# A change to a kernel

A Trainium2 kernel in raw Bass. Each change is traced through the code before it is run; then its result is given, and at the end why.

## The inputs

From the reference program:

~~~python
D_MODEL = 1024
BATCH = 1
SEQ = 512
DEPTH = 1
DEC_BATCH = 8
DEC_SEQ = 8
PAST_LEN = 2048
PAGE_SIZE = 128
HEAD_DIM = 64
MIX_WIDTH = D_MODEL
WIDTH_A = MIX_WIDTH // 2
WIDTH_B = MIX_WIDTH - WIDTH_A
N_HEADS_A = WIDTH_A // HEAD_DIM
N_HEADS_B = WIDTH_B // (2 * HEAD_DIM)
DILATED_CFG = ((128, 1), (512, 4), (2048, 16))
WIN_MAX = 2048
D_FF = 256 * math.ceil(8 * D_MODEL / 3 / 256)
CONV_W = 3
ROPE_THETA = 10000.0
Q_BLOCK = 128
EPS = 1e-5
DEEPNORM_ALPHA = (2 * DEPTH) ** 0.25
DEEPNORM_BETA = (8 * DEPTH) ** -0.25
kernel_name = 'dilated_diffattn_convffn_hybrid_step'
~~~

The reference program's inputs, by name, type and shape:

~~~text
x_prompt: float32 [1, 512, 1024]
x_sample: float32 [8, 8, 1024]
cache_win_k: float32 [1, 8, 2048, 8, 64]
cache_win_v: float32 [1, 8, 2048, 8, 64]
cache_k: float32 [1, 160, 128, 4, 128]
cache_v: float32 [1, 160, 128, 4, 128]
state_conv: float32 [1, 8, 2, 5632]
page_table: int32 [8, 16]
c_prompt: float32 [1, 1024]
c_sample: float32 [8, 1024]
w_ada: float32 [1, 1024, 6144]
b_ada: float32 [1, 6144]
w_in: float32 [1, 1024, 3072]
w_o: float32 [1, 1024, 1024]
lambda_q1: float32 [1, 64]
lambda_k1: float32 [1, 64]
lambda_q2: float32 [1, 64]
lambda_k2: float32 [1, 64]
subln_g: float32 [1, 128]
ln1_g: float32 [1, 1024]
ln1_b: float32 [1, 1024]
w_up: float32 [1, 1024, 5632]
b_up: float32 [1, 5632]
w_conv: float32 [1, 3, 5632]
b_conv: float32 [1, 5632]
w_down: float32 [1, 2816, 1024]
b_down: float32 [1, 1024]
ln2_g: float32 [1, 1024]
ln2_b: float32 [1, 1024]
~~~

## The kernel

This version passes the check below. Parts that the changes do not touch are left out, as marked.

~~~python
from contextlib import ExitStack
import concourse.bass as bass
from concourse import mybir
P = 128
F32 = mybir.dt.float32
F32R = mybir.dt.float32r
I32 = mybir.dt.int32
ALU = mybir.AluOpType
ACT = mybir.ActivationFunctionType
AX_X = mybir.AxisListType.X
D = 1024
KT_D = D // P
SEQ = 512
TP = SEQ // P
DB, DS = 8, 8
NS = DB * DS
NT = SEQ + NS
HALF_NT = NT // 2
PAST = 2048
PAGE = 128
N_PAGES = PAST // PAGE
WID = 512
MAPS = 8
DFF = 2816
FT = DFF // P
CH = 512
N_SLOTS = 4
SLOT = KT_D * CH
NEG = 3.0e38
BIG = 1.0e30
EPS = 1e-5
ALPHA = 2.0 ** 0.25
LAM_INIT = 0.2
C = 1 + DB
A_TILES = 10
B_TILES = N_PAGES
CHUNKS = [("ada", i) for i in range(4)] + [("in", i) for i in range(6)] \
    + [("o", i) for i in range(2)] + [("up", i) for i in range(11)] + [("down", i) for i in range(6)]
SLOT_OF = [0, 1, 2, 3] + [0, 1] * 3 + [i % 2 for i in range(19)]
CHUNK_AT = {c: i for i, c in enumerate(CHUNKS)}
def loads_of_slot(n):
    return sum(SLOT_OF[i] == SLOT_OF[n] for i in range(n + 1))
def chunk_before(n):
    return max((i for i in range(n) if SLOT_OF[i] == SLOT_OF[n]), default=None)
FIRST_LATE = CHUNK_AT[("o", 0)]
PIECES = [(n, k) for n in range(FIRST_LATE, len(CHUNKS)) for k in range(0, 6 if CHUNKS[n] in (("down", 2), ("down", 5)) else 8, 2)]
LATE_UNIT = {4: 3, 5: 6, 6: 10, 7: 13, 8: 16, 9: 20, 10: 23, 11: 26}
COPY_UNIT = {1: (0, "k"), 4: (0, "v"), 8: (1, "k"), 11: (1, "v"), 14: (2, "k"), 18: (2, "v"), 21: (3, "k"), 24: (3, "v")}
UP0 = range(8, 12)
def piece_count(q):
    return q + 1 - sum(p <= q for p in UP0)
def first_piece(n):
    return min(q for q, (c, k) in enumerate(PIECES) if c == n)
def build(nc, a, o, spill):
    ctx = ExitStack()
    with ctx:
        def sb(name, shape, dt=F32):
            return ctx.enter_context(nc.sbuf_tensor(name, shape, dt))
        def sem(name):
            return ctx.enter_context(nc.semaphore(name))
        wide = [ctx.enter_context(nc.psum_tensor(f"wide{i}", [P, 1024], F32)) for i in range(4)]
        def bk(i):
            return wide[i // 2][:, 512 * (i % 2):512 * (i % 2) + 512]
        shared = (("ring", [P, N_SLOTS * SLOT]), ("x_sb", [P, TP + 1, D]), ("ht", [P, KT_D, NT]), ("room", [P, 19712]))
        with ExitStack() as once:
            ring, x_sb, ht, room = (once.enter_context(nc.sbuf_tensor(name, shape, F32)) for name, shape in shared)
# ... lines 67 to 96 left out
        def slot(i, t=ring):
            return t[:, i * SLOT:(i + 1) * SLOT].rearrange("p (k n) -> p k n", k=KT_D)
        def part(t, at, n):
            return t[:, at:at + n]
        def pair_of(n, k, cols=slice(0, CH)):
            high = slot(2 if n < FIRST_LATE else 2 + SLOT_OF[n], ring_r)
            return high[:, k, cols], slot(SLOT_OF[n], ring_r)[:, k, cols]
# ... lines 104 to 109 left out
        def mod_s(ch):
            return (mod_early if ch < 4 else mod_late)[:, ch % 2, :]
# ... lines 112 to 131 left out
        NK, NV = 3, 4
# ... lines 133 to 172 left out
        NG_BUF = 6
# ... lines 174 to 178 left out
        def conv_out(i):
            return mix[0:18, 0:CH] if i % 2 == 0 else mix[0:18, 1536:1536 + CH]
# ... lines 181 to 285 left out
        spilled_last = sem("x1_last_tile_spilled")
        up0_high = sem("up0_high")
        up0_dve, up0_pool = sem("up0_rest_dve"), sem("up0_rest_pool")
        x1_back = sem("x1_reloaded")
        win_high = sem("w_in_high")
        win_pool = sem("w_in_rest_pool")
        win_dve = sem("w_in_rest_dve")
        win_free = sem("w_in_slice_used")
        wl_high = sem("late_weights_high")
        wl_rest = sem("late_weights_rest")
        wo_high = sem("w_o_high")
        ht_hi = sem("ht_high")
        ht_rest = sem("ht_rest_dve")
        ht_rest_p = sem("ht_rest_pool")
        mt_rest = sem("mt_rest")
        mt_hi = sem("mixed_high")
        g_split = sem("gated_split")
        g_used = sem("gated_used")
        n2_var, n2_rt, n2_fac = sem("norm2_variance"), sem("norm2_root"), sem("norm2_factors")
        n2_scaled, n2_w = sem("norm2_scaled"), sem("norm2_weighted")
        y_last = sem("y_sample_ready")
        st_done = sem("sample_tile_of_h2")
        copied = sem("window_copied")
        pb_s, pb_min, pb_exp = sem("pb_scores"), sem("pb_masked"), sem("pb_exp")
        pb_t, pb_pt, pb_pv, pb_o = sem("pb_transposed"), sem("pb_pt_copied"), sem("pb_pv"), sem("pb_out_taken")
        sa_ph = sem("sa_pt_copied_act")
        mt_a = sem("mixed_taken_act")
        block = ctx.enter_context(nc.Block())
        WO_TILES = [0, 1, TP, 2, 3]
        st_after = {1: [0, 1], 2: [2, 3], **{j: [j + 1] for j in range(3, 10)}}
        units = [(s, t) for s in range(6) for t in range(TP + 1)]
        rope_units = [n for n, (s, t) in enumerate(units) if s in (0, 1, 3, 4)]
        v_units = [n for n, (s, t) in enumerate(units) if s in (2, 5)]
        tr_units = [n for n in rope_units if not (units[n][0] in (1, 4) and units[n][1] == TP)]
        pa = [(0, n, qb) for n in range(8) for qb in range(4)] \
            + [(1, 2 * h + c, qb) for h in range(4) for qb in range(4) for c in range(2)]
        NU = 16
        pb = pa[NU:]
        PER = len(pb) // (2 * DB)
        sa = [(m, b) for b in range(DB) for m in range(2)]
        groups = {0: [4, 4, 2], 1: [4, 4, 4, 4]}
        NG = [sum(len(groups[m]) for m, b in sa[:w]) for w in range(17)]
        def d_units(n):
            return sum(k in rope_units for k in range(n + 1))
        def a_units(n):
            return sum(k in v_units for k in range(n + 1))
        last_t, last_store, n_stored = [], [], [0] * 4
        user = [None] * 4
        for r, n in enumerate(rope_units):
            sec, t = units[n]
            last_t.append(None if user[r % 4] is None else tr_units.index(user[r % 4]) + 1)
            last_store.append(n_stored[r % 4])
            if not (sec in (1, 4) and t == TP):
                user[r % 4] = n
                n_stored[r % 4] += sec in (1, 4)
        def ht_high_count(phase, k):
            return 9 * phase + (6 if k is None else k + 1 if k < 5 else k + 2)
        def up_bank(k):
            return wide[k % 3][:, :].rearrange("p (h t) -> p h t", h=2)[:, :, 0:HALF_NT]
        def slot_count(n):
            return 16 * sum(2 if CHUNKS[i][0] == "up" else 1 for i in range(n + 1) if SLOT_OF[i] == SLOT_OF[n])
        def k_count(m, w, g):
            G = NG[w] + g
            return 64 * (G // NK + 1)
        def v_count(m, w, g):
            G = NG[w] + g
            return 64 * (G // NV + 1)
        flat_k = {0: a["cache_win_k"][0], 1: a["cache_k"][0]}
        flat_v = {0: a["cache_win_v"][0], 1: a["cache_v"][0]}
        def values_by_act(w, g):
            return sa[w][0] == 1 and g >= 2
        def load_key_tail(eng, w):
            G = NG[w] + 2
            ks = G % NK
            if G >= NK:
                eng.wait_ge(kg_t, G - NK + 1)
            win_k = flat_k[0][sa[w][1]].rearrange("(g r) h d -> g r (h d)", r=16)
            for i in range(4):
                eng.dma_start(kraw[ks][32 * i:32 * i + 32, 0:2, :], win_k[96:128, 8 + i:16:4, :]).then_inc(kg_in[ks], 16)
        def load_new_keys(eng, w):
            m, b = sa[w]
            eng.dma_start(kn[0:DS, :], k_s[DS * b:DS * b + DS, m, :]).then_inc(kn_in, 16)
        def load_new_values(eng, w):
            m, b = sa[w]
            eng.dma_start(vn[0:DS, :], v_s[DS * b:DS * b + DS, m, :]).then_inc(vn_in, 16)
        def page_numbers(eng, b, g):
            at = N_PAGES * b + 4 * g
            _, numbers = nc.values_load_multi_w_load_instructions(pages[0:1, at:at + 4], engines=[eng.engine],
                                                                  min_val=0, max_val=a["cache_k"].shape[1] - 1)
            return numbers
        def load_values(eng, w, g):
            m, b = sa[w]
            win_v = flat_v[0][b].rearrange("(g r) h d -> g r (h d)", r=16)
            G = NG[w] + g
            vs = G % NV
            if G >= NV:
                eng.wait_ge(sa_vg, G - NV + 1)
            if m == 0 and g < 2:
                for t in range(4):
                    eng.dma_start(vg[vs][t:P:4, :, :],
                                  win_v[:, 4 * g + t, :].rearrange("(i m) f -> m i f", i=4)).then_inc(vg_in[vs], 16)
            elif m == 0:
                for t in range(2):
                    eng.dma_start(vg[vs][t:P:4, :, :],
                                  win_v[96:128, 8 + 4 * t:12 + 4 * t, :]).then_inc(vg_in[vs], 32)
            else:
                for t, pg in enumerate(page_numbers(eng, b, g)):
                    eng.dma_start(vg[vs][t:P:4, :, :],
                                  flat_v[1][bass.ds(pg, 1)].rearrange("a (i m) h d -> m (a i) (h d)", i=4))\
                        .then_inc(vg_in[vs], 16)
        @block.sync
        def _(sp):
            def load_chunk(n):
                kind, i = CHUNKS[n]
                if (prev := chunk_before(n)) is not None and CHUNKS[prev][0] == "down":
                    half, kg = divmod(CHUNKS[prev][1], 3)
                    sp.wait_ge(g_used, FT * half + min(FT, 8 * kg + 8))
                elif prev is not None:
                    sp.wait_ge(w_used, prev + 1)
                s = w_in_slot[SLOT_OF[n]]
                dst = slot(SLOT_OF[n])
                src = a[{"ada": "w_ada", "in": "w_in", "o": "w_o", "up": "w_up", "down": "w_down"}[kind]][0]
                src = src.rearrange("(k p) n -> p k n", p=P)
                if kind == "up":
                    for g in range(2):
                        sp.dma_start(dst[:, :, 256 * g:256 * g + 256],
                                     src[:, :, DFF * g + 256 * i:DFF * g + 256 * i + 256]).then_inc(s, 16)
                elif kind == "down":
                    half, kg = divmod(i, 3)
                    nk = min(8, FT - 8 * kg)
                    sp.dma_start(dst[:, 0:nk, :], src[:, 8 * kg:8 * kg + nk, CH * half:CH * half + CH]).then_inc(s, 16)
                else:
                    sp.dma_start(dst, src[:, :, CH * i:CH * i + CH]).then_inc(s, 16)
            sp.dma_start(ident[:, :], a["ident"]).then_inc(c_in, 16)
            sp.dma_start(c_r[0:1, :], a["c_prompt"]).then_inc(c_in, 16)
            sp.dma_start(c_r[1:C, :], a["c_sample"]).then_inc(c_in, 16)
            load_chunk(0)
            rows = lambda name: a[name].rearrange("l (r d) -> (l r) d", d=P)
            conv = a["w_conv"].rearrange("l j (r d) -> (l j) r d", d=P)
            sp.dma_start(vec_r[0:48, 0, :], rows("b_ada")).then_inc(early, 16)
            sp.dma_start(vec_r[48:92, 0, :], rows("b_up")).then_inc(early, 16)
# ... lines 427 to 446 left out
            def load_late(ch):
                if ch > 4:
                    sp.wait_ge(ada_mm, ch)
                src = a["w_ada"][0].rearrange("(k p) n -> p k n", p=P)
                sp.dma_start(late, src[:, :, CH * ch:CH * ch + CH]).then_inc(late_in, 16)
            def move_window(i, names=(("cache_win_k", "wks"), ("cache_win_v", "wvs"))):
                for name, dst in names:
                    sp.dma_start(o[dst][0, i, 0:PAST - DS], a[name][0, i, DS:PAST]).then_inc(copied, 16)
            def flat(ap):
                return ap.rearrange("t h d -> t (h d)")
            load_late(4)
            n_rope = n_v = 0
            for n, (s, t) in enumerate(units):
                kb_rows = slice(P * t, P * t + P)
                if s in (0, 3):
                    n_rope += 1
                elif s in (1, 4):
                    m = s // 3
                    sp.wait_ge(rope_ok, n_rope + 1)
                    if t < TP:
                        st = n_rope % 4
                        dst = flat((o["wkp"] if m == 0 else o["kkp"])[0, 0])[kb_rows, :]
                        sp.dma_start(dst, stage[:, st, :]).then_inc(stg[st], 16)
                    else:
                        if m == 0:
                            for b in range(DB):
                                sp.dma_start(flat(o["wks"][0, b])[PAST - DS:PAST, :],
                                             k_s[DS * b:DS * b + DS, 0, :]).then_inc(out_sem, 16)
                        else:
                            sp.dma_start(o["kks"][0].rearrange("b s h d -> (b s) (h d)"), k_s[:, 1, :]).then_inc(out_sem, 16)
                    n_rope += 1
                else:
                    m = s // 3
                    n_v += 1
                    sp.wait_ge(pj_a, n_v)
                    if t < TP:
                        dst = flat((o["wvp"] if m == 0 else o["kvp"])[0, 0])[kb_rows, :]
                        sp.dma_start(dst, vp[:, t, m, :]).then_inc(out_sem, 16)
                    elif m == 0:
                        for b in range(DB):
                            sp.dma_start(flat(o["wvs"][0, b])[PAST - DS:PAST, :],
                                         v_s[DS * b:DS * b + DS, 0, :]).then_inc(out_sem, 16)
                    else:
                        sp.dma_start(o["kvs"][0].rearrange("b s h d -> (b s) (h d)"), v_s[:, 1, :]).then_inc(out_sem, 16)
                if t == TP:
                    if s < 4:
                        load_chunk(6 + s)
                for ch, at in LATE_UNIT.items():
                    if at == n and ch < 11:
                        load_late(ch + 1)
                if n in COPY_UNIT:
                    i, which = COPY_UNIT[n]
                    move_window(i, (("cache_win_k", "wks") if which == "k" else ("cache_win_v", "wvs"),))
            sp.wait_ge(page_in, 16)
            sp.wait_ge(w_used, CHUNK_AT[("in", 4)] + 1)
            def load_keys(w, g):
                m, b = sa[w]
                G = NG[w] + g
                ks = G % NK
                if G >= NK:
                    sp.wait_ge(kg_t, G - NK + 1)
                if m == 0:
                    win_k = flat_k[0][b].rearrange("(g r) h d -> g r (h d)", r=16)
                    sp.dma_start(kraw[ks][:, :, :], win_k[:, 4 * g:4 * g + 4, :]).then_inc(kg_in[ks], 64)
                else:
                    for t, pg in enumerate(page_numbers(sp, b, g)):
                        sp.dma_start(kraw[ks][:, t, :], flat_k[1][bass.ds(pg, 1)].rearrange("a p h d -> (a p) (h d)"))\
                            .then_inc(kg_in[ks], 16)
            load_keys(0, 0)
            load_keys(0, 1)
            sp.wait_ge(w_used, CHUNK_AT[("in", 5)] + 1)
            sp.wait_ge(ada_mm, 12)
            load_key_tail(sp, 0)
            for w in range(1, len(sa) + 1):
                here = len(groups[sa[w][0]]) if w < len(sa) else 0
                if here:
                    load_keys(w, 0)
                    load_keys(w, 1)
                load_values(sp, w - 1, 0)
                if here == 4:
                    load_keys(w, 2)
                load_values(sp, w - 1, 1)
                if here == 4:
                    load_keys(w, 3)
                if sa[w - 1][0] == 0:
                    load_values(sp, w - 1, 2)
                if here:
                    sp.wait_ge(kn_t, w)
                    load_new_keys(sp, w)
                if w >= 2:
                    sp.wait_ge(sa_pv, w - 1)
                    load_new_values(sp, w - 1)
            sp.wait_ge(sa_s, len(sa))
            for n in range(FIRST_LATE, FIRST_LATE + 2):
                load_chunk(n)
            sp.wait_ge(sa_pv, len(sa))
            sp.dma_start(x_sb[:, 0:TP, :], a["x_prompt"][0].rearrange("(t p) d -> p t d", p=P)).then_inc(x_back, 16)
            sp.dma_start(x_sb[0:NS, TP, :], a["x_sample"].rearrange("b s d -> (b s) d")).then_inc(x_back, 16)
            sp.wait_ge(sa_fin, 2)
            for i, name in enumerate(("ln1_g", "ln1_b")):
                sp.dma_start(ln1[:, i, :], a[name].to_broadcast([P, D])).then_inc(ln_in, 16)
            sp.dma_start(st_r, a["state_conv"][0].rearrange("b j f -> (b j) f")).then_inc(st_in, 16)
            for i, t in enumerate(WO_TILES):
                if i == TP:
                    load_chunk(FIRST_LATE + 2)
                sp.wait_ge(x1_ok, i + 1)
                rows = P if t < TP else NS
                sp.dma_start(spill[P * t:P * t + rows, :], x_sb[0:rows, t, :]).then_inc(spilled if i < TP else spilled_last, 16)
            load_chunk(FIRST_LATE + 3)
            sp.wait_ge(st_mm, 11)
            for i, name in enumerate(("b_down", "ln2_g", "ln2_b")):
                sp.dma_start(ln2[:, i, :], a[name].to_broadcast([P, D])).then_inc(ln2_in, 16)
            for n in range(FIRST_LATE + 4, FIRST_LATE + 13):
                load_chunk(n)
                if n < FIRST_LATE + 12:
                    i = n - FIRST_LATE - 4
                    move_window(4 + i // 2, ((("cache_win_k", "wks"), ("cache_win_v", "wvs"))[i % 2],))
            load_chunk(FIRST_LATE + 13)
            sp.wait_ge(spilled, 16 * TP)
            sp.wait_ge(spilled_last, 16)
            sp.wait_ge(up_mm, 2 * FT)
            sp.dma_start(x_sb[:, 0:TP, :], spill[0:SEQ, :].rearrange("(t p) d -> p t d", p=P)).then_inc(x1_back, 16)
            sp.dma_start(x_sb[0:NS, TP, :], spill[SEQ:NT, :]).then_inc(x1_back, 16)
            load_chunk(FIRST_LATE + 14)
            for i in range(11):
                if i in (4, 8):
                    load_chunk(FIRST_LATE + 14 + i // 4)
                sp.wait_ge(us_a, i + 1)
                sp.dma_start(o["cp"][0, 0][:, CH * i:CH * i + CH], conv_out(i)[0:2, :]).then_inc(conv_st[i % 2], 16)
                sp.dma_start(o["cs"][0].rearrange("b j f -> (b j) f")[:, CH * i:CH * i + CH],
                             conv_out(i)[2:18, :]).then_inc(conv_st[i % 2], 16)
            for n in range(FIRST_LATE + 17, len(CHUNKS)):
                load_chunk(n)
            for t in range(TP + 1):
                if t < TP:
                    sp.wait_ge(y_out, t + 1)
                    sp.dma_start(o["yp"][0, P * t:P * t + P, :], x_sb[:, t, :]).then_inc(stored, 16)
                else:
                    sp.wait_ge(y_last, 1)
                    sp.dma_start(o["ys"].rearrange("b s d -> (b s) d"), x_sb[0:NS, t, :]).then_inc(stored, 16)
            sp.wait_ge(stored, 16 * (TP + 1))
            sp.wait_ge(conv_st[0], 32 * 6)
            sp.wait_ge(conv_st[1], 32 * 5)
            sp.wait_ge(copied, 16 * 2 * DB)
            sp.wait_ge(out_sem, 16 * (TP * 2 + 2 * DB + 2))
            for st in range(4):
                sp.wait_ge(stg[st], 16 * n_stored[st])
        @block.gpsimd
        def _(pool):
            nc.gpsimd.memset(p_tail[:, :, :], 0.0).then_inc(tail_zero, 1)
            nc.gpsimd.memset(small[:, :], 0.0).then_inc(new_zero, 1)
            pool.wait_ge(new_zero, 1)
            def rest_of_ht(phase):
                if phase == 1:
                    for i in (1, 3):
                        pool.wait_ge(up0_high, i + 1)
                        n, kk = PIECES[UP0[i]]
                        high, rest = pair_of(n, slice(kk, kk + 2))
                        nc.gpsimd.tensor_tensor(rest, slot(SLOT_OF[n])[:, kk:kk + 2, :], high.bitcast(F32), ALU.subtract)\
                            .then_inc(up0_pool, 1)
                for k in range(1, KT_D, 2):
                    pool.wait_ge(ht_hi, ht_high_count(phase, k))
                    nc.gpsimd.tensor_tensor(ht_r[:, k, 0:SEQ], ht[:, k, 0:SEQ], ht_high_r[:, k, 0:SEQ].bitcast(F32),
                                            ALU.subtract).then_inc(ht_rest_p, 1)
            jobs = [(n, "rope", r) for r, n in enumerate(rope_units)]
            jobs += [(5 * c - 1.4, "split", c) for c in range(6)]
            for _, what, r in sorted(jobs):
# ... lines 614 to 626 left out
                s, t = units[rope_units[r]]
                sample_k = s in (1, 4) and t == TP
                pool.wait_ge(pj_d, r + 1)
                if not sample_k and r >= 4:
                    if (prev := last_t[r]) is not None:
                        pool.wait_ge(qk_t, prev)
# ... lines 633 to 644 left out
            pool.wait_ge(qk_d, len(tr_units) - 2 * TP)
            for w, (m, b) in enumerate(sa):
                if w >= 2:
                    pool.wait_ge(sa_s, w - 1)
# ... lines 649 to 652 left out
            def rest_of_piece(q):
                n, k = PIECES[q]
                if q < 8:
                    pool.wait_ge(wo_high, q + 1)
                else:
                    pool.wait_ge(wl_high, piece_count(q) - 8)
                w = slot(SLOT_OF[n])[:, k:k + 2, :]
                high, rest = pair_of(n, slice(k, k + 2))
                nc.gpsimd.tensor_tensor(rest, w, high.bitcast(F32), ALU.subtract).then_inc(wl_rest, 1)
# ... lines 662 to 684 left out
        def _(act):
# ... lines 686 to 689 left out
            def high_of_ht(phase, mm, by_dve, by_act, shift, scale, bank):
# ... lines 691 to 696 left out
                for f in range(1, KT_D, 2):
                    if phase == 0 and f == 5:
                        act.wait_ge(ada_ok, 4)
                        n = CHUNK_AT[("in", 0)]
# ... lines 701 to 723 left out
            for n, (s, t) in enumerate(units):
                if n in v_units:
                    jobs.append((n, "v", n))
                if n in tr_units and s in (0, 3) and t < TP:
                    jobs.append((n + 2.5, "q", n))
            for _, what, n in sorted(jobs):
# ... lines 730 to 755 left out
            def probs_b(y):
                u = NU + y
                act.wait_ge(pb_min, y + 1)
                if y >= 2:
                    act.wait_ge(pb_t, y - 1)
                w = P * (pb[y][2] + 1)
                nc.scalar.activation(p_b[:, y % 2, 0:w], s_m[:, y % 2, 0:w], ACT.Exp, bias=mn[:, u:u + 1], scale=-1.0,
                                     accum_out=rs[:, u:u + 1]).then_inc(pb_exp, 1)
            def copy_b(y):
                act.wait_ge(pb_t, y + 1)
                if y >= 2:
                    act.wait_ge(pb_pv, y - 1)
                w = P * (pb[y][2] + 1)
                nc.scalar.activation(pt_b[:, y % 2, 0:w], bk(6)[:, 0:w], ACT.Copy).then_inc(pb_pt, 1)
            def take_out(w):
                act.wait_ge(sa_pv, w + 1)
                nc.scalar.activation(o_s[:, w, :], bk(4)[:, 0:P], ACT.Copy).then_inc(sa_o, 1)
            act.wait_ge(tail_zero, 1)
            for w, (m, b) in enumerate(sa):
                n = 32 * sum(groups[m])
                act.wait_ge(sa_min, w + 1)
                for h in range(2):
# ... lines 778 to 788 left out
                    nc.scalar.activation(p_s[:, h, n:n + 32], sm_n[:, h, :], ACT.Exp, bias=blk_o[:, h:h + 1], scale=-1.0,
                                         accum_out=rs_n[:, h, w:w + 1]).then_inc(sa_exp, 1)
                if w + 1 < len(sa) and sa[w + 1][0] == 0:
                    load_key_tail(act, w + 1)
                if w:
# ... lines 794 to 796 left out
                if values_by_act(w, 2):
                    load_values(act, w, 2)
                probs_b(PER * w)
                if w:
                    copy_b(PER * w - 1)
                act.wait_ge(sa_t, 2 * w + 2)
                if w >= 1:
                    act.wait_ge(sa_pv, w)
                full = P * len(groups[m])
                nc.scalar.activation(pt_s[:, 1, 0:full], bk(3)[:, 0:full], ACT.Copy).then_inc(sa_ph, 1)
                if values_by_act(w, 3):
                    load_values(act, w, 3)
                probs_b(PER * w + 1)
                copy_b(PER * w)
            probs_b(len(pb) - 1)
            copy_b(len(pb) - 2)
            take_out(len(sa) - 1)
            copy_b(len(pb) - 1)
            act.wait_ge(rms_sq, 1)
            nc.scalar.activation(rms[:, 1, :], rms[:, 0, :], ACT.Sqrt).then_inc(rms_rt, 1)
            def high_of_wo(q):
                n, k = PIECES[q]
                act.wait_ge(w_in_slot[SLOT_OF[n]], slot_count(n))
                nc.scalar.activation(pair_of(n, slice(k, k + 2))[0], slot(SLOT_OF[n])[:, k:k + 2, :], ACT.Copy).then_inc(wo_high, 1)
# ... lines 821 to 870 left out
            def scale_norm(t):
                rows = P if t < TP else NS
                act.wait_ge(n2_fac, t + 1)
                x = x_sb[0:rows, t, :]
                nc.scalar.activation(x, x, ACT.Identity, bias=mv2[0:rows, t, 4:5], scale=mv2[0:rows, t, 3:4]).then_inc(n2_scaled, 1)
# ... lines 876 to 881 left out
        def _(dve):
            steps = [0]
            def then(ins):
                steps[0] += 1
                ins.then_inc(dve_seq, 1)
                dve.wait_ge(dve_seq, steps[0])
# ... lines 888 to 909 left out
            def ada_rows(ch):
                dve.wait_ge(ada_mm, ch + 1)
                if ch >= 2:
                    dve.wait_ge(ada_tt, ch - 1)
                nc.vector.tensor_copy(mod_s(ch), bk(6)).then_inc(ada_ms, 1)
            def ada_sum(ch):
                dve.wait_ge(ada_tt, ch + 1)
                nc.vector.tensor_tensor(mod_t[:, 4 * ch:4 * ch + 4, :],
                                        bk(7)[:, 0:64].rearrange("p (c r) -> p c r", c=4)[:, :, 0:C],
                                        bada[:, 4 * ch:4 * ch + 4][:, :, None].to_broadcast([P, 4, C]), ALU.add)\
                    .then_inc(ada_ok, 1)
            def high_of_piece(q):
                n, k = PIECES[q]
                dve.wait_ge(w_in_slot[SLOT_OF[n]], slot_count(n))
                nc.vector.tensor_copy(pair_of(n, slice(k, k + 2))[0], slot(SLOT_OF[n])[:, k:k + 2, :]).then_inc(wl_high, 1)
            def modulate_sample(mm, done, shift, scale, bank):
                dve.wait_ge(mm, 1)
                src = bank.rearrange("p (f b s) -> p f b s", f=KT_D, b=DB)
                dst = ht[:, :, SEQ:NT].rearrange("p f (b s) -> p f b s", b=DB)
                col = lambda at: mod_t[:, at:at + 8, 1:C][:, :, :, None].to_broadcast([P, KT_D, DB, DS])
                then(nc.vector.tensor_tensor(dst, src, col(scale), ALU.mult))
                nc.vector.tensor_tensor(dst, dst, col(shift), ALU.add).then_inc(done, 1)
            def modulate(mm, done, shift, scale, bank, tiles=range(0, KT_D, 2)):
                for f in tiles:
                    dve.wait_ge(mm, f + 2)
                    nc.vector.tensor_scalar(ht[:, f, 0:SEQ], bank(f), mod_t[:, scale + f, 0:1],
                                            mod_t[:, shift + f, 0:1], ALU.mult, ALU.add).then_inc(done, 1)
            def rest_of_ht(phase, f):
                dve.wait_ge(ht_hi, ht_high_count(phase, f))
                at, cols = (slice(0, KT_D), slice(SEQ, NT)) if f is None else (f, slice(0, SEQ))
                nc.vector.tensor_tensor(ht_r[:, at, cols], ht[:, at, cols], ht_high_r[:, at, cols].bitcast(F32),
                                        ALU.subtract).then_inc(ht_rest, 1)
            def split_in(c, k):
                n = CHUNK_AT[("in", c)]
                if c == 0 and k % 2 == 0:
                    return
                if k == (c == 0):
# ... lines 947 to 973 left out
            jobs = [(n, "rope", n) for n in rope_units]
            jobs += [(n + 2.5, "t", n) for n in tr_units if not (units[n][0] in (0, 3) and units[n][1] < TP)]
            jobs += [(5 * c - 1.4, "split", c) for c in range(1, 6)]
            jobs += [(n - 0.5, "late_rows", ch) for ch, n in LATE_UNIT.items()]
# ... lines 978 to 1018 left out
            def turn_keys(w, g, tiles=None):
                m, b = sa[w]
                G = NG[w] + g
                dve.wait_ge(kg_in[G % NK], k_count(m, w, g))
                if G >= NK:
                    dve.wait_ge(sa_g, G - NK + 1)
                for t in tiles or range(groups[m][g]):
                    last = nc.vector.transpose(ktg[:, G % NK, :, 32 * t:32 * t + 32],
                                               kraw[G % NK][:, t, :].rearrange("p (g d) -> p g d", d=32))
                if t == groups[m][g] - 1:
                    last.then_inc(kg_t, 1)
            dve.wait_ge(tables, 16 * 8)
# ... lines 1031 to 1064 left out
            def mask_b(y):
                w = P * (pb[y][2] + 1)
                dve.wait_ge(pb_s, y + 1)
                if y >= 2:
                    dve.wait_ge(pb_exp, y - 1)
                else:
                    dve.wait_ge(pa_exp, NU)
                nc.vector.tensor_tensor_reduce(out=s_m[:, y % 2, 0:w], in0=bk(5)[:, 0:w], in1=maskt[:, pb[y][0], SEQ - w:SEQ],
                                               scale=1.0, scalar=NEG, op0=ALU.add, op1=ALU.min,
                                               accum_out=mn[:, NU + y:NU + y + 1]).then_inc(pb_min, 1)
# ... lines 1075 to 1095 left out
            def turn_new(w):
                dve.wait_ge(kn_in, 16 * (w + 1))
                if w >= 1:
                    dve.wait_ge(sa_s, w)
                nc.vector.transpose(ktn[0:32, :, :], kn[0:32, :].rearrange("p (g d) -> p g d", d=32))\
                    .then_inc(kn_t, 1)
            for g in range(2, len(groups[0])):
                turn_keys(0, g)
            dve.wait_ge(new_zero, 3)
            turn_new(0)
            for w, (m, b) in enumerate(sa):
                n = 32 * sum(groups[m])
                dve.wait_ge(sa_s, w + 1)
                if w >= 1:
# ... lines 1110 to 1126 left out
                nc.vector.transpose(blk_o, blk_r).then_inc(sa_min, 1)
                last_g = len(groups[sa[w + 1][0]]) if w + 1 < len(sa) else 0
                if last_g:
                    turn_keys(w + 1, 0)
# ... lines 1131 to 1136 left out
                if w:
                    out_b(PER * w - 2)
                full = P * len(groups[m])
                dve.wait_ge(sa_t, 2 * w + 1)
                if w >= 1:
# ... lines 1142 to 1179 left out
            def split_mixed(f):
                dve.wait_ge(mt_a, f + 1)
                high = mt_high_r[:, f, 0:SEQ]
                then(nc.vector.tensor_copy(high, ht[:, f, 0:SEQ]))
                nc.vector.tensor_tensor(ht_r[:, f, 0:SEQ], ht[:, f, 0:SEQ], high.bitcast(F32), ALU.subtract).then_inc(mt_rest, 1)
# ... lines 1185 to 1187 left out
            jbq = lambda ap: ap.rearrange("p (j b q) -> p j b q", b=DB, j=4)
            dve.wait_ge(sa_pv, len(sa))
            nc.vector.tensor_copy(tok(0), bjq(bk(1)[:, 0:256])).then_inc(sa_fin, 1)
            then(nc.vector.tensor_copy(jbq(ob_t), bjq(bk(2)[:, 0:256])))
# ... lines 1192 to 1206 left out
            def norm(t, rows, g_row, b_row, k):
                x = x_sb[0:rows, t, :]
                for h in range(2):
                    then(nc.vector.bn_stats(stat[0:rows, h, :], x[:, 512 * h:512 * h + 512]))
                then(nc.vector.bn_aggr(mv[0:rows, 0:2], stat[0:rows, :, :].rearrange("p h s -> p (h s)")))
                nc.vector.tensor_scalar(mv[0:rows, 1:2], mv[0:rows, 1:2], EPS, None, ALU.add).then_inc(n_var, 1)
                dve.wait_ge(n_rt, k + 1)
                then(nc.vector.reciprocal(mv[0:rows, 3:4], mv[0:rows, 2:3]))
                then(nc.vector.tensor_scalar(x, x, mv[0:rows, 0:1], mv[0:rows, 3:4], ALU.subtract, ALU.mult))
                then(nc.vector.tensor_tensor(x, x, g_row[0:rows], ALU.mult))
                return nc.vector.tensor_tensor(x, x, b_row[0:rows], ALU.add)
# ... lines 1218 to 1249 left out
            def split_gated(z):
                f, b = z % FT, z % NG_BUF
                if z >= NG_BUF:
                    dve.wait_ge(g_used, z - NG_BUF + 1)
                then(nc.vector.tensor_copy(g_high_r[:, b, :], gt[:, f, :]))
                nc.vector.tensor_tensor(g_rest_r[b], gt[:, f, :], g_high_r[:, b, :].bitcast(F32), ALU.subtract)\
                    .then_inc(g_split, 1)
# ... lines 1257 to 1279 left out
            def add_half(half, t):
                rows, kind = (P, 0) if t < TP else (NS, 1)
                cols = slice(CH * half, CH * half + CH)
                j = (TP + 1) * half + t
                dve.wait_ge(dn_mm, j + 1)
                nc.vector.tensor_tensor(y3[0:rows], bk(j % 8)[0:rows], gate2[0:rows, kind, cols], ALU.mult).then_inc(dn_d, 1)
                dve.wait_ge(dn_d, j + 1)
                x = x_sb[0:rows, t, cols]
                then(nc.vector.tensor_tensor(x, x, y3[0:rows], ALU.add))
                then(nc.vector.bn_stats(stat2[0:rows, t, half, :], x))
# ... lines 1290 to 1321 left out
            def weight_norm(t):
                rows = P if t < TP else NS
                x = x_sb[0:rows, t, :]
                dve.wait_ge(n2_scaled, t + 1)
                nc.vector.tensor_tensor(x, x, ln2[0:rows, 1, :], ALU.mult).then_inc(n2_w, 1)
# ... lines 1327 to 1344 left out
        def _(pe):
            def landed(n):
                pe.wait_ge(w_in_slot[SLOT_OF[n]], slot_count(n))
# ... lines 1348 to 1368 left out
            def ada_sum(ch):
                pe.wait_ge(ada_mm, ch + 1)
                pe.wait_ge(ada_ms, ch + 1)
                if ch < 4:
                    pe.sem_inc(w_used, 1)
                if ch:
                    pe.wait_ge(ada_ok, ch)
                for c in range(4):
                    last = nc.tensor.matmul(bk(7)[:, 16 * c:16 * c + C], mod_s(ch)[:, P * c:P * c + P], sum9[:, :],
                                            start=True, stop=True)
                last.then_inc(ada_tt, 1)
            pe.wait_ge(bank6_zero, 1)
            pe.wait_ge(c_cp, 1)
            def turn_sample(mm, bank):
                for f in range(KT_D):
                    last = nc.tensor.transpose(bank[:, NS * f:NS * f + NS], x_sb[0:NS, TP, P * f:P * f + P], ident[0:NS, 0:NS])
                last.then_inc(mm, 1)
            def turn_tile(bank, t, f):
                return nc.tensor.transpose(bank[:, P * t:P * t + P], x_sb[:, t, P * f:P * f + P], ident[:, :])
# ... lines 1388 to 1408 left out
            def product(out, left, right, first, last):
                nc.tensor.matmul(out, left[0], right[0], start=first, stop=False)
                nc.tensor.matmul(out, left[0], right[1], start=False, stop=False)
                return nc.tensor.matmul(out, left[1], right[0], start=False, stop=last)
            for n in range(len(units) + 3):
                for c, at in LATE_UNIT.items():
# ... lines 1415 to 1418 left out
                if n < len(units):
# ... lines 1420 to 1427 left out
                    for k in range(KT_D):
                        if t == 0:
                            if k % 2 == 0:
                                pe.wait_ge(win_pool, 4 * s + k // 2 + 1)
                            else:
                                pe.wait_ge(win_dve, 4 * s + k // 2 + 1)
                        if n == 0 and k % 2 == 0:
                            pe.wait_ge(ht_rest, k // 2 + 1)
                        elif n == 0:
# ... lines 1437 to 1440 left out
                        last = product(bk(n % 4)[0:rows, :], (ht_high_r[:, k, cols], ht_r[:, k, cols]),
                                       pair_of(ch, k), k == 0, k == KT_D - 1)
                        if t == TP and k < KT_D - 1:
                            last.then_inc(win_free, 1)
                    last.then_inc(pj_mm, 1)
# ... lines 1446 to 1449 left out
                if (n - 2) in tr_units:
# ... lines 1451 to 1454 left out
                    if k >= 2:
                        s2, t2 = units[tr_units[k - 2]]
                        by_act = [x for x in tr_units[:k - 1] if units[x][0] in (0, 3) and units[x][1] < TP]
                        if s2 in (0, 3) and t2 < TP:
                            pe.wait_ge(qk_a, len(by_act))
                        else:
# ... lines 1461 to 1470 left out
            def prompt_scores(u, bank):
                m, n, qb = pa[u]
                at = slice(64 * (n % 2), 64 * (n % 2) + 64)
                return nc.tensor.matmul(bank[:, 0:P * (qb + 1)], qt[at, 4 * m + n // 2, P * qb:P * qb + P],
                                        kt[at, 4 * m + n // 2, 0:P * (qb + 1)], start=True, stop=True)
            def prompt_turn(u, bank):
                for kb in range(pa[u][2] + 1):
                    last = nc.tensor.transpose(bank[:, P * kb:P * kb + P], p_b[:, u % 2, P * kb:P * kb + P], ident[:, :])
                return last
            def prompt_weigh(u, bank):
                m, n, qb = pa[u]
                for kb in range(qb + 1):
                    last = nc.tensor.matmul(bank[:, 0:P], pt_b[:, u % 2, P * kb:P * kb + P],
                                            vp[:, kb, m, P * (n // 2):P * (n // 2) + P], start=(kb == 0), stop=(kb == qb))
                return last
# ... lines 1486 to 1500 left out
            def scores_b(y):
                pe.wait_ge(pb_min, y)
                prompt_scores(NU + y, bk(5)).then_inc(pb_s, 1)
            def turn_b(y):
                pe.wait_ge(pb_exp, y + 1)
                if y:
                    pe.wait_ge(pb_pt, y)
                prompt_turn(NU + y, bk(6)).then_inc(pb_t, 1)
            def weigh_b(y):
                pe.wait_ge(pb_pt, y + 1)
                if y:
                    pe.wait_ge(pb_o, y)
                prompt_weigh(NU + y, bk(7)).then_inc(pb_pv, 1)
            def prompt_step(y):
                if y >= 2:
                    weigh_b(y - 2)
                if 1 <= y <= len(pb):
                    turn_b(y - 1)
                if y < len(pb):
                    scores_b(y)
# ... lines 1521 to 1524 left out
            def score(w, h, bank, keys, at, nk):
                for d in range(2):
                    for nn in range(4):
                        g = 2 * (4 * h + nn) + d
                        last = nc.tensor.matmul(bank[32 * nn:32 * nn + 32, at:at + nk],
                                                qbd[:, w % 2, g].rearrange("p i q -> p (i q)"), keys[:, g, 0:nk],
                                                start=(d == 0), stop=(d == 1), skip_group_check=True)
                return last
            def score_group(w, g):
                m, b = sa[w]
                G = NG[w] + g
                if g == 0:
                    pe.wait_ge(q_bd, w + 1)
                    if w >= 1:
                        pe.wait_ge(sa_min, w)
                        pe.wait_ge(sa_exp, 2 * w)
                pe.wait_ge(kg_t, G + 1)
                score(w, 0, bk(0), ktg[:, G % NK], P * g, 32 * groups[m][g])
                score(w, 1, bk(1), ktg[:, G % NK], P * g, 32 * groups[m][g]).then_inc(sa_g, 1)
            def score_new(w):
                pe.wait_ge(kn_t, w + 1)
                if w >= 2:
                    pe.wait_ge(pb_o, PER * (w - 1))
                score(w, 0, bk(7), ktn, 384, 32)
                score(w, 1, bk(7), ktn, 416, 32).then_inc(sa_s, 1)
            def weigh_group(w, g):
                m, b = sa[w]
                G = NG[w] + g
                pe.wait_ge(vg_in[G % NV], v_count(m, w, g))
                for i in range(4):
                    for j in range(4):
                        at = P * g + 32 * i + 16 * (j % 2)
                        last = nc.tensor.matmul(bk(4)[32 * j:32 * j + 16, 0:P], pt_s[:, j // 2, at:at + 16],
                                                vg[G % NV][:, i, P * j:P * j + P], start=(g == 0 and i == 0),
                                                stop=False, skip_group_check=True)
                last.then_inc(sa_vg, 1)
            for g in range(len(groups[0])):
                score_group(0, g)
            score_new(0)
            for w, (m, b) in enumerate(sa):
                n = 32 * sum(groups[m])
                prompt_step(PER * w)
                for h in range(2):
                    pe.wait_ge(sa_exp, 2 * w + h + 1)
                    if w >= 1:
                        pe.wait_ge(sa_pt, 2 * w)
                        pe.wait_ge(sa_ph, w)
                    for u in range(len(groups[m])):
                        src = p_tail[:, h, :] if groups[m][u] == 2 else p_s[:, h, P * u:P * u + P]
                        nc.tensor.transpose(bk(2 + h)[:, P * u:P * u + P], src, perm[:, :])
                    if h == 0 and w:
                        pe.wait_ge(sa_o, w)
                    nc.tensor.transpose(bk(4)[0:32, P + P * h:2 * P + P * h], p_s[:, h, n:n + 32], perm[:, :]).then_inc(sa_t, 1)
                nxt = groups[sa[w + 1][0]] if w + 1 < len(sa) else []
                for g in range(len(nxt)):
                    score_group(w + 1, g)
# ... lines 1581 to 1587 left out
                pe.wait_ge(sa_ph, w + 1)
                for g in range(len(groups[m])):
                    weigh_group(w, g)
                    if g == 1:
# ... lines 1592 to 1595 left out
                for j in range(4):
                    at = 16 * (j % 2)
                    last = nc.tensor.matmul(bk(4)[32 * j:32 * j + 16, 0:P], ptn[0:DS, j // 2, at:at + 16],
                                            vn[0:DS, P * j:P * j + P], start=False, stop=True, skip_group_check=True)
                last.then_inc(sa_pv, 1)
            prompt_step(len(pb))
            prompt_step(len(pb) + 1)
            pe.wait_ge(sa_exp, 32)
            for h in range(2):
                nc.tensor.matmul(bk(0)[:, 0:16], sums[:, h, :], rs_s[:, h, :], start=(h == 0), stop=False)
                nc.tensor.matmul(bk(0)[:, 0:16], sums[:, h, :], rs_x[:, h, :], start=False, stop=False)
                last = nc.tensor.matmul(bk(0)[:, 0:16], sums[:, h, :], rs_n[:, h, :], start=False, stop=(h == 1))
            last.then_inc(sa_l, 1)
            def turn_mixed(f):
                if f >= 4:
                    pe.wait_ge(mt_a, f - 3)
                for t in range(TP):
                    last = nc.tensor.transpose(bk(4 + (f + 1) % 4)[:, P * t:P * t + P], mixv[:, t, P * f:P * f + P], ident[:, :])
                last.then_inc(mt_mm, 1)
            pe.wait_ge(sa_o, len(sa))
            pe.wait_ge(sa_pt, 2 * len(sa))
            pe.wait_ge(pb_pt, len(pb))
            pe.wait_ge(pb_o, len(pb))
            for f in range(4):
                turn_mixed(f)
            pe.wait_ge(sa_n, 1)
            pe.wait_ge(sa_ph, len(sa))
            for w, (m, b) in enumerate(sa):
                last = nc.tensor.matmul(bk(1 + m)[:, 32 * b:32 * b + 32], o_s[:, w, :], pick[:, :], start=True, stop=True)
            last.then_inc(sa_x, 1)
# ... lines 1626 to 1645 left out
            for j in range(2 * (TP + 1)):
# ... lines 1647 to 1652 left out
                for k in range(KT_D):
                    if i == 0 and k % 2 == 0:
                        pe.wait_ge(wl_rest, 4 * half + k // 2 + 1)
                    if j == 0:
# ... lines 1657 to 1714 left out
            for k in range(1, 2 * FT):
# ... lines 1716 to 1720 left out
                for kk in range(KT_D):
                    if k % 4 == 0 and kk % 2 == 0:
                        pe.wait_ge(wl_rest, piece_count(8 + k + kk // 2))
                    for h in range(2):
# ... lines 1725 to 1731 left out
            def last_rows(i):
                if i >= 2:
                    pe.wait_ge(us_a, i - 1)
                for c in range(4):
                    last = nc.tensor.transpose(bk(6 + i % 2)[0:18, P * c:P * c + P], u_last[:, 4 * i + c, :], ident[:, :])
                last.then_inc(us_mm, 1)
            pe.wait_ge(up_u, 2 * FT)
            pe.wait_ge(up_x, 2 * FT - 2)
            for half in range(2):
# ... lines 1741 to 1745 left out
                for f, t in steps:
                    n = CHUNK_AT[("down", 3 * half + f // 8)]
                    z, j = FT * half + f, (TP + 1) * half + t
                    if t == 0:
                        if half == 0 and f == 10:
                            pe.wait_ge(up_x, 2 * FT)
                        if half == 0 and f % 2 == 0:
                            last_rows(f // 2)
                        if half == 1 and f == 0:
                            pe.wait_ge(us_a, 11)
                        pe.wait_ge(g_split, z + 1)
                        pe.wait_ge(wl_rest, piece_count(first_piece(n) + (f % 8) // 2))
                    if f == 0 and j >= 8:
                        pe.wait_ge(dn_d, j - 7)
                    rows = P if t < TP else NS
# ... lines 1761 to 1770 left out
def constants():
# ... lines 1772 to 1783 left out
    def penalty(dist):
        n = sum(((dist >= 0) & (dist <= w) & (dist % d == 0)).astype(int) for w, d in ((128, 1), (512, 4), (2048, 16)))
        return np.where(n > 0, -np.log(np.maximum(n, 1)), BIG).astype(f32)
# ... lines 1787 to 1797 left out
    for h in range(2):
        for r in range(P):
            for out in range(P):
                j, n2 = out // 32, min((out % 32) // 8, 1)
                sums[h, r, out] = 4 * h + r // 32 == 2 * j + n2 and r % 8 == out % 8
    c["sums"] = sums.transpose(1, 0, 2).copy()
    r = np.arange(P)
# ... lines 1805 to 1816 left out
_OUTS = [("yp", (1, SEQ, D)), ("ys", (DB, DS, D)),
# ... lines 1818 to 1822 left out
def kernel(**inputs):
    import numpy as _np
    import concourse.bacc as _bacc
    from concourse.bass_utils import run_bass_kernel_spmd as _run
    nc = _bacc.Bacc("TRN2", target_bir_lowering=False, num_devices=1, dynamic_dma_scratch_size=1024)
    arrays, ins, outs = {}, {}, {}
    for name, value in {**inputs, **constants()}.items():
        value = _np.ascontiguousarray(value)
        arrays[f"in_{name}"] = value
        ins[name] = nc.dram_tensor(f"in_{name}", value.shape, mybir.dt.from_np(value.dtype), kind="ExternalInput").ap()
    for name, shape in _OUTS:
        outs[name] = nc.dram_tensor(f"out_{name}", shape, F32, kind="ExternalOutput").ap()
    spill = nc.dram_tensor("x1_spill", (NT, D), F32).ap()
# ... lines 1836 to 1839 left out
~~~

## The check

Each version is built for the chip and then run in the instruction-level simulator with its race detector on. The run must end, and the outputs must be finite and agree with the reference within bounds. A version can fail by a data race, a semaphore race, a deadlock, NaN or inf, wrong values, a read of memory that it has not written, or a refusal by the build. The simulator fills memory that was never written with NaN and refuses most reads of bytes that still belong to an earlier tile.

## Change 1, to the kernel above

~~~diff
--- before.py
+++ after.py
@@ -353,7 +353,7 @@
         flat_k = {0: a["cache_win_k"][0], 1: a["cache_k"][0]}
         flat_v = {0: a["cache_win_v"][0], 1: a["cache_v"][0]}
         def values_by_act(w, g):
-            return sa[w][0] == 1 and g >= 2
+            return False
         def load_key_tail(eng, w):
             G = NG[w] + 2
             ks = G % NK
~~~

### Trace

1. The diff has one hunk. The body of `values_by_act(w, g)` changes from `sa[w][0] == 1 and g >= 2` to `False`. It touches no shape, bank or tag directly. It governs the printed callers `if values_by_act(w, 2): load_values(act, w, 2)` and `if values_by_act(w, 3): load_values(act, w, 3)` on the scalar queue, hence the slots `vg[G % NV]`, the semaphores `vg_in[...]`, the waits on `sa_vg`, and the register loads in `page_numbers(act, ...)`.

2. The set of units affected. `sa = [(m, b) for b in range(DB) for m in range(2)]`, so w = 0, 2, 4, ... have m = 0 and w = 1, 3, ..., 15 have m = 1. `groups = {0: [4, 4, 2], 1: [4, 4, 4, 4]}`, so NG = 0, 3, 7, 10, 14, ... The old predicate was true for g = 2 and 3 of every odd w: G = 5, 6 for w = 1; G = 12, 13 for w = 3; and at the end G = 54, 55 for w = 15 (NG[15] = 52). All sixteen loads leave the scalar queue.

3. Does another queue pick these loads up? On the sync queue, for each w - 1, the lines are `load_values(sp, w - 1, 0)`, `load_values(sp, w - 1, 1)` and `if sa[w - 1][0] == 0: load_values(sp, w - 1, 2)`. The last tests m itself, not `values_by_act`, so it stays false for m = 1. The sync queue therefore loads g = 0, 1, 2 for m = 0, and only g = 0, 1 for m = 1. Group 3 is loaded by no printed sync line at all. The sync loop is printed whole. The pool loop over `sa` has four lines left out after `pool.wait_ge(sa_s, w - 1)`, and the scalar loop has three left out at 794 to 796; these cannot be read. No printed line supplies a substitute.

4. Who consumes the missing values? PE runs `for g in range(len(groups[m])): weigh_group(w, g)`, so for w = 1 it takes g = 0 to 3. Each begins `pe.wait_ge(vg_in[G % NV], v_count(m, w, g))` with `v_count` = 64 * (G // 4 + 1).

5. First trips by hand. w = 0: G = 0, 1, 2 use slots 0, 1, 2 with wait 64. G = 0 and 1 post four DMAs of 16 each, giving 64; G = 2 posts two of 32, giving 64. All are met. w = 1: G = 3 uses slot 3, wait 64, four pages of 16 from sync, met. G = 4 uses slot 0, wait 128; the sync load waits for `sa_vg` >= 1 and brings slot 0 to 128, met. G = 5 uses slot 1, wait 64 * (5 // 4 + 1) = 128. Slot 1 holds only the 64 from G = 1. PE stops here with `sa_vg` = 5.

6. Can a later load into slot 1 lift it to 128 by accident, giving stale or wrong data instead of a stop? The next use of slot 1 is G = 9 (w = 2, g = 2, m = 0, from sync). Its `load_values` first does `eng.wait_ge(sa_vg, G - NV + 1)`, which is `sa_vg` >= 6. `sa_vg` rises only on the last matmul of `weigh_group`, and PE needs G = 5 finished to reach 6. The substitute increment thus waits for PE, and PE waits for the increment. G = 7 and 8 need 4 and 5, which are met, but they fill slots 3 and 0 and do not help.

7. The rest of the machine. PE never reaches `sa_pv` = 2 for w = 1, so `take_out(1)` on the scalar engine blocks, and sync blocks at `load_values(sp, 2, 2)` or earlier at the key load for G = 13, whose wait is `kg_t` >= 11. Nothing on these queues bypasses the wait: instructions behind it stay behind it.

8. Could another fault be met before the stop? Removing loads removes writes to `vg` and adds none. The remaining loads into each slot keep their `sa_vg` guards, so no new unordered overwrite appears. Matmuls of G = 5 never start, so unwritten or stale `vg` bytes are not read. The scalar queue merely loses register loads and DMAs, and the Trainium skill's DMA page places a semaphore wait on the issuing sequencer, so the scalar queue also drops its own `sa_vg` waits without harm.

9. Forecast. The value loads of groups 2 and 3 of every m = 1 unit have no printed issuer, PE waits for 128 on `vg_in[1]` while it can hold only 64, and the next increment waits on PE. The stop is certain on every schedule, given the printed lines; only an unseen fallback on another queue would avert it. A deadlock is expected first.

Verdict before the run: it deadlocks (chance of passing: 3 in 100).

### Result

The version deadlocked.

~~~text
DeadlockException: Deadlock detected!
simulate(): machine quiescent with 53 timeline(s) still parked — deadlock:
  core 0 I-3446: parked on SemWait { wait: SyncWait { sync_type: semaphore, id: 167, ant_name: Some("sa_scores"), wait_mode: sem_ge_imm, wait_value: Some(4), wait_reg: None }, receive_overhead_ns: 35 }
  core 0 I-4120: parked on SemWait { wait: SyncWait { sync_type: semaphore, id: 173, ant_name: Some("sa_pv"), wait_mode: sem_ge_imm, wait_value: Some(2), wait_reg: None }, receive_overhead_ns: 8 }
  core 0 I-5856: parked on SemWait { wait: SyncWait { sync_type: semaphore, id: 245, ant_name: Some("pb_scores"), wait_mode: sem_ge_imm, wait_value: Some(7), wait_reg: None }, receive_overhead_ns: 11 }
[cut]
~~~

## Trying a fix

Steps 3, 5 and 6 found this fault. The parked waits for `sa_pv` 2, `sa_scores` 4 and `pb_scores` 7 fit PE stopped in unit 1 at G = 5. Sync must issue groups 2 and 3 of every m = 1 unit, keeping them off the scalar queue.

~~~diff
--- before.py
+++ after.py
@@ -529,6 +529,6 @@
                 if here == 4:
                     load_keys(w, 3)
-                if sa[w - 1][0] == 0:
-                    load_values(sp, w - 1, 2)
+                for g in range(2, len(groups[sa[w - 1][0]])):
+                    load_values(sp, w - 1, g)
                 if here:
                     sp.wait_ge(kn_t, w)
~~~

Each of the 58 value groups is now issued once, in order, by sync, so every slot reaches `v_count`. The new risk is sync blocking before `load_new_keys(sp, w)`. Group 3 of unit w - 1 needs `sa_vg` >= NG[w - 1], which unit w - 2 reaches with keys and new values already issued, so no cycle appears. More page register loads on sync and the left-out lines remain smaller risks. Sync already waits for `page_in`. A pass is likely. Chance of passing: 90 in 100.

The patched version passed the check.

The run confirms that sync can issue all the released value groups without a deadlock; the patched version was not run on a chip. The patch cures the fault and keeps `return False`. "Each of the 58 value groups" is wrong: 8 * (3 + 4) = 56. The fits of `sa_scores` and `pb_scores` rest partly on left-out lines, which hold the other calls of `score_new` and `prompt_step`; that of `sa_pv` follows from the printed `weigh_group` loop. Sync now waits on `sa_vg` for these groups before `load_new_keys(sp, w)`; the loop could likely stand after that call, which no run tested.

## Why change 1 failed

The deciding rule comes from the code: a wait needs an issuer of its increments, and that issuer must not itself wait for what lies behind the wait. Before the change the scalar queue issued groups 2 and 3 of every m = 1 unit, so each use of a slot had its full count. A chip would hang too; the Trainium skill's hang page lists an unsatisfiable set of semaphore waits as a cause.

The trace in hindsight. The forecast was right, and by the right cause. Step 5 decided it and step 6 closed the only printed escape. Step 3 falls short in one place: it names only lines 794 to 796 as left out of the scalar loop, where lines 778 to 788 are left out too. It left open an unseen fallback in the omitted pool and scalar lines; the deadlock, and the pass of the patched version, settle that no such fallback served. Step 7's choice of where sync stops rests partly on left-out vector lines, and the message does not settle it. The call `take_out(1)` that it names is not printed either.

To carry over. When a predicate that assigns loads to one queue is switched off, check that another queue's condition covers every unit it released, and compare each slot's posted increments with the consumer's wait.
